# A change to a kernel

A Trainium2 kernel in raw Bass. Each change is traced through the code before it is run; then its result is given, and at the end why.

## The inputs

From the reference program:

~~~python
D_MODEL = 1024
BATCH = 1
SEQ = 256
DEPTH = 2
A_QK_DIM = 64
A_V_DIM = 2 * A_QK_DIM
A_WIDTH = D_MODEL // 2
A_HEADS = A_WIDTH // A_V_DIM
Q_BLOCK = 128
ROPE_THETA = 10000.0
POOL_WINDOWS = (2, 4, 8, 16)
B_WIDTH = D_MODEL // 2
POOL_GROUP = B_WIDTH // len(POOL_WINDOWS)
AB_IN = 3 * A_WIDTH + B_WIDTH
C_DIM = 128
C_HEADS = D_MODEL // C_DIM
C_IN = 4 * D_MODEL
CHUNK = 64
D_FF = ((8 * D_MODEL // 3 + 255) // 256) * 256
ALPHA = (2 * DEPTH) ** 0.25
BETA = (8 * DEPTH) ** -0.25
LN_EPS = 1e-5
N_AB = (DEPTH + 1) // 2
N_C = DEPTH // 2
kernel_name = "diffattn_pool_hgrn2_macaron_deepnorm"
_drawn_inputs = setup_inputs
def setup_inputs(seed: int = 0) -> dict:
    key = jax.random.key(seed)
    ks = jax.random.split(key, 20)
    def n(k, shape, s):
        return jax.random.normal(k, shape, jnp.float32) * s
    x = n(ks[0], (BATCH, SEQ, D_MODEL), 1.0)
    offsets = jax.random.randint(ks[1], (BATCH, 1), 0, 4096, dtype=jnp.int32)
    positions = offsets + jnp.arange(SEQ, dtype=jnp.int32)[None, :]
    return {
        "x": x,
        "positions": positions,
        "ln_gain": 1.0 + n(ks[2], (DEPTH, 3, D_MODEL), 0.05),
        "ln_bias": n(ks[3], (DEPTH, 3, D_MODEL), 0.02),
        "ffn1_w_in": n(ks[4], (DEPTH, D_MODEL, 2 * D_FF), D_MODEL ** -0.5),
        "ffn1_w_out": n(ks[5], (DEPTH, D_FF, D_MODEL), BETA * D_FF ** -0.5),
        "ffn2_w_in": n(ks[6], (DEPTH, D_MODEL, 2 * D_FF), D_MODEL ** -0.5),
        "ffn2_w_out": n(ks[7], (DEPTH, D_FF, D_MODEL), BETA * D_FF ** -0.5),
        "ab_w_in": n(ks[8], (N_AB, D_MODEL, AB_IN), D_MODEL ** -0.5),
        "ab_w_o": n(ks[9], (N_AB, A_WIDTH + B_WIDTH, D_MODEL), BETA * (A_WIDTH + B_WIDTH) ** -0.5),
        "diff_lambda": n(ks[10], (N_AB, 4, A_QK_DIM), 0.1),
        "diff_subln": 1.0 + n(ks[11], (N_AB, A_V_DIM), 0.05),
        "pool_w": n(ks[12], (N_AB, len(POOL_WINDOWS), POOL_GROUP, POOL_GROUP), POOL_GROUP ** -0.5),
        "pool_scale": 1.0 + n(ks[13], (N_AB, B_WIDTH), 0.1),
        "c_w_in": n(ks[14], (N_C, D_MODEL, C_IN), D_MODEL ** -0.5),
        "c_w_o": n(ks[15], (N_C, D_MODEL, D_MODEL), BETA * D_MODEL ** -0.5),
        "c_norm": 1.0 + n(ks[16], (N_C, C_DIM), 0.05),
        "hgrn_gamma": n(ks[17], (DEPTH, D_MODEL), 0.1),
    }
def setup_inputs(seed=0):
    import zlib
    import numpy as np
    out = dict(_drawn_inputs(seed))
    spreads = {}
    factors = {'diff_subln': 5.021, 'pool_scale': 2.676, 'c_norm': 5.266, 'hgrn_gamma': 8.0}
    for name, (base, spread) in spreads.items():
        noise = np.random.default_rng([zlib.crc32(name.encode()), seed]).standard_normal(out[name].shape)
        drawn = base * np.exp(spread * noise) if base else spread * noise
        out[name] = __import__('jax').numpy.asarray(drawn.astype(out[name].dtype))
    for name, factor in factors.items():
        out[name] = (out[name] * factor).astype(out[name].dtype)
    return out
~~~

## The kernel

This version passes the check below. Parts that the changes do not touch are left out, as marked.

~~~python
from contextlib import ExitStack
import concourse.bass as bass
from concourse import mybir
ALU = mybir.AluOpType
ACT = mybir.ActivationFunctionType
AX = mybir.AxisListType
F32 = mybir.dt.float32
F32R = mybir.dt.float32r
I32 = mybir.dt.int32
U8 = mybir.dt.uint8
P = 128
D = 1024
SEQ = 256
TT = SEQ // P
KB = D // P
# ... lines 16 to 22 left out
UNIT = 2048
RAW = 3
RING = 6
# ... lines 26 to 28 left out
DEPTH = 2
ALPHA = (2 * DEPTH) ** 0.25
LN_EPS = 1e-5
LAMBDA_INIT = 0.2
# ... lines 33 to 43 left out
ORDER = ("F0", "AB", "F1", "F2", "C", "F3")
def build(nc, x, positions, ln_gain, ln_bias, ffn1_w_in, ffn1_w_out, ffn2_w_in, ffn2_w_out, ab_w_in, ab_w_o,
          diff_lambda, diff_subln, pool_w, pool_scale, c_w_in, c_w_o, c_norm, hgrn_gamma, consts, out):
    with ExitStack() as ctx:
        def sb(name, shape, dt=F32):
            return ctx.enter_context(nc.sbuf_tensor(name, shape, dt))
        def sem(name):
            return ctx.enter_context(nc.semaphore(name))
        raw = sb("raw", [P, RAW, UNIT])
        w_hi = sb("w_hi", [P, RING, UNIT], F32R)
        w_lo = sb("w_lo", [P, RING, UNIT], F32R)
        x_tok = sb("x_tok", [P, TT, D])
        xT_hi = sb("xT_hi", [P, KB, SEQ], F32R)
        xT_lo = sb("xT_lo", [P, KB, SEQ], F32R)
        hT_hi = sb("hT_hi", [P, 2, 512], F32R)
        hT_lo = sb("hT_lo", [P, 2, 512], F32R)
        ffn_tok = sb("ffn_tok", [P, 2, TT, FC])
        ln_gb = sb("ln_gb", [P, 2, D])
        arena = sb("arena", [P, 8704])
        decay = sb("decay", [P, N_DECAY, P], F32R)
# ... lines 64 to 70 stand in the diff
        mhalf = sb("mhalf", [P, 8])
        cols = sb("cols", [P, 8])
        lam = sb("lam", [P, 8])
        sm_max = sb("sm_max", [P, TT, 2, 2])
        sm_sum = sb("sm_sum", [P, TT, 2, HEADS_A])
        sm_fac = sb("sm_fac", [P, TT, 4])
        eps_sum = sb("eps_sum", [P, TT, HEADS_A])
        pos_f = sb("pos_f", [P, TT])
        ssq = sb("ssq", [P, 2, 8])
        kq_own = sb("kq_own", [P, 2, TT, 2])
        pos_i = sb("pos_i", [P, TT], I32)
        psum = ctx.enter_context(nc.psum_tensor("psum", [P, 8, 512], F32))
        bank = [psum[:, i] for i in (0, 1, 4, 5, 2, 3, 6, 7)]
        pair = [psum[:, 2 * i:2 * i + 2] for i in (0, 2, 1, 3)]
        Y = [bank[0:2], bank[2:4]]
        G = bank[4:6]
# ... lines 87 to 94 left out
        y_done, var_ready, rstd_ready, x_ready = sem("y_done"), sem("var_ready"), sem("rstd_ready"), sem("x_ready")
        xT_done, xT_hi_ready, xT_lo_ready = sem("xT_done"), sem("xT_hi_ready"), sem("xT_lo_ready")
        dve_step, act_step, pool_step = sem("dve_step"), sem("act_step"), sem("pool_step")
        out_stored = sem("out_stored")
        S = {n: sem(n) for n in (
            "ab_tables_landed", "pool_tables_landed", "angles_ready", "sincos_ready", "lambda_products", "lambda_exps",
            "rope_done", "u_ready", "v_ready", "qkT_done", "qkT_ready",
            "scores_done", "maxima_ready", "probs_ready", "weights_ready", "weightsT_done", "weightsT_ready", "o_done",
            "eps_ready", "o_squares", "o_rms", "o_ready", "oT_done", "oT_hi", "oT_lo",
            "dT_done", "dT_ready", "poolT_done", "poolT_hi", "poolT_lo",
# ... lines 105 to 110 left out
        AB_CHUNKS = (0, 1, 2, 3)
# ... lines 112 to 116 left out
        for name, n in (("F0", FFN_UNITS), ("AB", 2 * len(AB_CHUNKS) + 4), ("F1", FFN_UNITS), ("F2", FFN_UNITS),
                        ("C", 2 * len(C_CHUNKS) + 4), ("F3", FFN_UNITS)):
            if name in ORDER:
# ... lines 120 to 125 left out
        NORMS = {"F0": (0, 0.5 / ALPHA), "AB": (1, 1.0 / ALPHA), "F1": (2, 0.5 / ALPHA),
                 "F2": (3, 0.5 / ALPHA), "C": (4, 1.0 / ALPHA), "F3": (5, 0.5 / ALPHA)}
        SILUS = {"F0": 0, "F1": 1, "F2": 2, "F3": 3}
        BEFORE_C = "F2" if "C" in ORDER else None
        BEFORE_AB = "F0" if "AB" in ORDER else None
        CHUNKS_BEFORE, n = {}, 0
        for name in ORDER:
# ... lines 133 to 136 left out
        for m, name in enumerate(ORDER):
            if name in FFN:
                kinds = "AB" + "ABO" * (NC - 1) + "Y"
            else:
                kinds = "AB" * len(AB_CHUNKS if name == "AB" else C_CHUNKS) + "OOOY"
            for kind in kinds:
# ... lines 143 to 148 left out
                else:
                    used_by.append((y_done, 4 * (m + 1), 0))
        block = ctx.enter_context(nc.Block())
        def region(a, *shape):
            n = 1
            for s in shape:
                n *= s
            v = arena[:, a:a + n]
            if len(shape) == 2:
                v = v.rearrange("p (a b) -> p a b", a=shape[0])
# ... lines 159 to 164 stand in the diff
        v_tok = region(1024, TT, 512)
        qk_rot = region(2048, 2, TT, 512)
        u_tok = region(2048, TT, 512)
        qT = region(4096, HEADS_A, SEQ)
        dT = region(5120, 4, SEQ)
# ... lines 170 to 179 left out
        wts = [ln_gb[:, 0, 0:256].rearrange("p (h k) -> p h k", h=2),
               ln_gb[:, 0, 512:1024].rearrange("p (h k) -> p h k", h=2)]
        wT = [ln_gb[:, 1, 0:256].rearrange("p (h b f) -> p h b f", h=2, b=1),
              ln_gb[:, 1, 512:1024].rearrange("p (h b f) -> p h b f", h=2, b=2)]
# ... lines 184 to 199 left out
        gam = region(1536, 2, D)
        lb_tmp = region(7168, D)
# ... lines 202 to 205 left out
        def _(sp):
            def load_gate_up(n, n_static, w, kh, c):
                load_halves(n, n_static, w, kh, 2, 0, c)
            def load_halves(n, n_static, w, kh, parts, g0, c):
                if not (type(n) is int and n < RAW):
                    sp.wait_ge(lo_ready, n - RAW + 1)
                dst = raw[:, n_static % RAW].rearrange("p (k g f) -> p k g f", k=4, g=2)
                src = w.rearrange("(k p) (g f) -> p k g f", p=P, g=parts)
                for g in range(2):
                    sp.dma_start(dst[:, :, g], src[:, 4 * kh:4 * kh + 4, g0 + g, bass.ds(c * FC, FC)]
                                 ).then_inc(raw_landed[n_static % RAW], 16)
            def load_rows(n, n_static, w, c):
                sp.wait_ge(lo_ready, n - RAW + 1)
                for k in range(2):
                    sp.dma_start(raw[:, n_static % RAW, k * D:(k + 1) * D], w[bass.ds((2 * c + k) * P, P), :]
                                 ).then_inc(raw_landed[n_static % RAW], 16)
            for name in ORDER:
                s0 = phases[name]
                if name in FFN:
# ... lines 225 to 228 left out
                    if s0 == 0:
                        sp.dma_start(x_tok[:, 1], x[0, P:2 * P]).then_inc(x_landed[1], 16)
# ... lines 231 to 233 left out
                    with sp.Fori(0, NPAIR) as i:
                        for par in range(2):
                            a = s0 + 5 + 3 * par
                            for kh in range(2):
                                load_gate_up(i * 6 + (a + kh), a + kh, wi, kh, i * 2 + (2 + par))
                            load_rows(i * 6 + (a + 2), a + 2, wo, i * 2 + (1 + par))
# ... lines 240 to 244 left out
                else:
                    w_in, w_out, order = ((ab_w_in[0], ab_w_o[0], AB_CHUNKS) if name == "AB"
                                          else (c_w_in[0], c_w_o[0], C_CHUNKS))
                    for j, c in enumerate(order):
                        for kh in range(2):
# ... lines 250 to 253 left out
                            sp.wait_ge(lo_ready, n - RAW + 1)
                            for k in range(0, 4, 2):
                                sp.dma_start(
                                    raw[:, n % RAW, k * 512:(k + 2) * 512].rearrange("p (k f) -> p k f", k=2),
                                    w_in.rearrange("(k p) f -> p k f", p=P)[:, 4 * kh + k:4 * kh + k + 2,
                                                                            c * 512:(c + 1) * 512]
                                ).then_inc(raw_landed[n % RAW], 16)
# ... lines 261 to 272 stand in the diff
            def step(ins):
                steps[0] += 1
                ins.then_inc(act_step, 1)
                act.wait_ge(act_step, steps[0])
            def split_hi(n, i=None):
                slot, use = n % RAW, n // RAW
                if n >= N_UNITS:
                    return
                if i is None:
                    act.wait_ge(raw_landed[slot], 32 * (use + 1))
# ... lines 283 to 285 left out
                else:
                    used, value, per_iteration = used_by[n - RING]
                    act.wait_ge(raw_landed[slot], i * (32 * RING // RAW) + 32 * (use + 1))
                    act.wait_ge(used, i * per_iteration + value)
                nc.scalar.copy(w_hi[:, n % RING], raw[:, slot]).then_inc(hi_ready, 1)
# ... lines 291 to 298 left out
            def ffn_hidT(name, c, par):
                act.wait_ge(hidT_done, c + (SILUS[name] * NH + 1))
                nc.scalar.copy(hT_hi[:, par], T[0]).then_inc(hidT_hi, 1)
            def ffn(name, m):
# ... lines 303 to 328 left out
                with act.Fori(0, NPAIR) as i:
                    for par in range(2):
                        n, c = s0 + 8 + 3 * par, i * 2 + (2 + par)
# ... lines 332 to 335 left out
                        ffn_hidT(name, c, par)
# ... lines 337 to 425 left out
            def mix_c(m):
# ... lines 427 to 429 left out
                for g in range(GROUPS):
                    par = g % 2
                    for slot, (j, t) in enumerate(SLOTS[g]):
# ... lines 433 to 446 left out
                        else:
# ... lines 448 to 451 left out
                            nc.scalar.copy(val[:, par, t], src[:, 0:256]).then_inc(S["val_ready"], 1)
# ... lines 453 to 486 left out
            def log_decay(g):
                par = g % 2
# ... lines 489 to 492 left out
                nc.scalar.copy(hT_hi[:, par].rearrange("p (t f) -> p t f", t=TT), logf).then_inc(S["logf_hi"], 1)
# ... lines 494 to 522 left out
            act.dma_start(x_tok[:, 0], x[0, 0:P]).then_inc(x_landed[0], 16)
# ... lines 524 to 527 left out
            for m, name in enumerate(ORDER):
# ... lines 529 to 535 left out
        def _(dve):
            steps = [0]
            def step(ins):
                steps[0] += 1
                ins.then_inc(dve_step, 1)
                dve.wait_ge(dve_step, steps[0])
            def split_lo(n, i=None):
# ... lines 543 to 545 left out
                nc.vector.tensor_tensor(w_lo[:, n % RING], raw[:, n % RAW], w_hi[:, n % RING].bitcast(F32),
                                        ALU.subtract).then_inc(lo_ready, 1)
            def xT_split(m, t):
                for h in range(2):
                    dve.wait_ge(xT_hi_ready, 4 * m + 2 * t + h + 1)
                    dst = (slice(None), slice(4 * h, 4 * h + 4), slice(t * P, (t + 1) * P))
                    nc.vector.tensor_tensor(xT_lo[dst], T[h].rearrange("p (k f) -> p k f", k=4),
                                            xT_hi[dst].bitcast(F32), ALU.subtract).then_inc(xT_lo_ready, 1)
            def norm_stats(name, t):
                n, factor = NORMS[name]
                y = Y if name in FFN else Y_MIX[name]
                for h in range(2):
                    dve.wait_ge(y_done, 4 * n + 2 * t + h + 1)
                    xs = x_tok[:, t, h * 512:(h + 1) * 512]
# ... lines 560 to 566 stand in the diff
                dve.wait_ge(gb_landed, 32 * (n + 1))
                for h in range(2):
                    xs = x_tok[:, t, h * 512:(h + 1) * 512]
                    ins = nc.vector.scalar_tensor_tensor(out=xs, in0=xs, scalar=mv[:, t, 0:1],
# ... lines 571 to 584 stand in the diff
                norm_scale(name, t)
            def ffn_hidden(name, t, g, nth, hid):
                dve.wait_ge(silu_ready, nth + (2 * SILUS[name] * NC + 1))
                nc.vector.tensor_tensor(hid, g[:, FC:2 * FC], ffn_tok[:, 0, t], ALU.mult).then_inc(hid_ready, 1)
            def ffn_hidT(name, c, par):
                dve.wait_ge(hidT_hi, c + (SILUS[name] * NH + 1))
                nc.vector.tensor_tensor(hT_lo[:, par], T[0], hT_hi[:, par].bitcast(F32),
                                        ALU.subtract).then_inc(hidT_lo, 1)
            def ffn(name, m):
# ... lines 594 to 598 left out
                if m:
                    norm(ORDER[m - 1], 1)
# ... lines 601 to 628 left out
                with dve.Fori(0, NPAIR) as i:
                    for par in range(2):
                        n, c = s0 + 8 + 3 * par, i * 2 + (2 + par)
# ... lines 632 to 635 left out
                        ffn_hidT(name, c, par)
                n, c = s0 + FFN_UNITS - 1, NC - 1
                if name == BEFORE_AB:
                    head_constants()
                split_lo(n)
                split_lo(n + 1)
                ffn_hidden(name, 0, G[0], c * 2, ffn_tok[:, 1, 0])
                split_lo(n + 2)
# ... lines 644 to 653 stand in the diff
                                        tile_half(hT_hi[:, 0], t).bitcast(F32), ALU.subtract).then_inc(hidT_lo, 1)
            def rope_tables():
                dve.wait_ge(S["ab_tables_landed"], 16 * 5)
                step(nc.vector.tensor_copy(pos_f[:], pos_i[:]))
                a3 = ang[:, 0].rearrange("p (t f) -> p t f", t=TT)
                for t in range(TT):
                    step(nc.vector.tensor_scalar(a3[:, t], invf, pos_f[:, t:t + 1], None, ALU.mult))
                step(nc.vector.tensor_scalar(ang[:, 1], ang[:, 0], 0.15915494309189535, ROUND, ALU.mult, ALU.add))
                step(nc.vector.tensor_scalar(ang[:, 2], ang[:, 1], ROUND, None, ALU.subtract))
                src = ang[:, 0]
                for part in (TWO_PI_1, TWO_PI_2, TWO_PI_3):
                    step(nc.vector.scalar_tensor_tensor(out=ang[:, 3], in0=ang[:, 2], scalar=-part, in1=src,
                                                        op0=ALU.mult, op1=ALU.add))
                    src = ang[:, 3]
                step(nc.vector.tensor_scalar(ang[:, 4], ang[:, 3], 3.1415925, -3.1415925, ALU.min, ALU.max))
                step(nc.vector.tensor_scalar(ang[:, 1], ang[:, 4], -1.0, None, ALU.mult))
                step(nc.vector.tensor_tensor(ang[:, 1], ang[:, 1], ang[:, 4], ALU.max))
                nc.vector.tensor_scalar(ang[:, 5], ang[:, 1], -1.0, 1.5707963267948966, ALU.mult, ALU.add
                                        ).then_inc(S["angles_ready"], 1)
                for a in range(2):
                    ins = nc.vector.tensor_tensor_reduce(out=ang[:, 2], in0=lamv[:, 2 * a], in1=lamv[:, 2 * a + 1],
                                                         scale=1.0, scalar=0.0, op0=ALU.mult, op1=ALU.add,
                                                         accum_out=lam[:, a:a + 1])
                    if a == 0:
                        step(ins)
                    else:
                        ins.then_inc(S["lambda_products"], 1)
            def head_constants():
                dve.wait_ge(S["lambda_exps"], 1)
                step(nc.vector.tensor_tensor(lam[:, 4:5], lam[:, 3:4], lam[:, 2:3], ALU.subtract))
                step(nc.vector.tensor_scalar(lam[:, 5:6], lam[:, 4:5], LAMBDA_INIT, None, ALU.subtract))
                factor = (1.0 - LAMBDA_INIT) * P ** 0.5
                step(nc.vector.tensor_scalar(cols[:, 0:1], cols[:, 0:1], factor, None, ALU.mult))
            def rope(i, t):
# ... lines 688 to 692 left out
                cs = sincos[:, 1, t].unsqueeze(1).to_broadcast([P, 8, 32])
                for a in range(2):
                    nc.vector.tensor_tensor(o[:, :, a], g[:, :, a], cs, ALU.mult)
                if 2 * t + i:
                    dve.wait_ge(S["rope_done"], 2 * t + i)
                for a in range(2):
                    ins = nc.vector.tensor_tensor(tmp[:, :, a], g[:, :, 1 - a], sn, ALU.mult)
                step(ins)
                nc.vector.tensor_tensor(o[:, :, 0], o[:, :, 0], tmp[:, :, 0], ALU.subtract)
                nc.vector.tensor_tensor(o[:, :, 1], o[:, :, 1], tmp[:, :, 1], ALU.add).then_inc(S["rope_done"], 1)
            def mix_ab(m):
                s0 = phases["AB"]
                xT_split(m, 0)
                norm(ORDER[m - 1], 1)
# ... lines 707 to 728 left out
                for g in range(4):
                    dve.wait_ge(S["poolT_hi"], 2 * (g // 2) + 2)
                    nc.vector.scalar_tensor_tensor(
                        out=xT_lo[:, 4 + g], in0=bank[4 + g // 2][:, (g % 2) * SEQ:(g % 2 + 1) * SEQ],
                        scalar=cols[:, 2 + g:3 + g], in1=xT_hi[:, 4 + g].bitcast(F32),
                        op0=ALU.mult, op1=ALU.subtract).then_inc(S["poolT_lo"], 1)
                split_lo(s0 + AHEAD + 8)
                split_lo(s0 + AHEAD + 9)
                for t in range(TT):
                    dve.wait_ge(S["o_rms"], t + 1)
                    nc.vector.tensor_tensor(o_tok[:, t].rearrange("p (h f) -> p h f", h=4),
                                            T[t].rearrange("p (h f) -> p h f", h=4),
                                            ssq[:, 1, 4 * t:4 * t + 4].unsqueeze(2).to_broadcast([P, 4, P]),
                                            ALU.mult).then_inc(S["o_ready"], 1)
                split_lo(s0 + AHEAD + 10)
                for t in range(TT):
                    dve.wait_ge(S["oT_hi"], t + 1)
                    nc.vector.scalar_tensor_tensor(
                        out=xT_lo[:, 0:4, t * P:(t + 1) * P], in0=bank[2 + t].rearrange("p (h f) -> p h f", h=4),
                        scalar=cols[:, 0:1], in1=xT_hi[:, 0:4, t * P:(t + 1) * P].bitcast(F32),
                        op0=ALU.mult, op1=ALU.subtract).then_inc(S["oT_lo"], 1)
# ... lines 750 to 761 left out
            def weights(it):
                hp, t = it // 2, it % 2
                hs = slice(2 * hp, 2 * hp + 2)
# ... lines 765 to 789 left out
            def lower_bound(part):
                cs = slice(part * 256, (part + 1) * 256)
# ... lines 792 to 797 left out
            def mix_c(m):
# ... lines 799 to 801 left out
                for g in range(GROUPS):
                    par = g % 2
                    for slot, (j, t) in enumerate(SLOTS[g]):
# ... lines 805 to 808 left out
                        if g == 0 and slot == 0:
                            dve.wait_ge(x_ready, 4 * m)
                            nc.vector.tensor_copy(ln_gb[:], gam).then_inc(S["bound_ready"], 1)
# ... lines 812 to 815 left out
                        if j == 0:
# ... lines 817 to 823 left out
                            nc.vector.scalar_tensor_tensor(out=f, in0=f, scalar=1e-18, in1=lb,
                                                           op0=ALU.max, op1=ALU.add).then_inc(S["f_ready"], 1)
                            for h in range(2):
                                hs = slice(h * P, (h + 1) * P)
# ... lines 828 to 865 left out
            def head_factors(hd):
# ... lines 867 to 869 left out
                nc.vector.tensor_tensor(fac[:, 0], fac[:, 0],
                                        bass.AP(a.tensor, a.offset, [a.ap[0], (3 * P, 2), (1, P)]), ALU.mult)
                for l, half in enumerate(LEVELS):
# ... lines 873 to 875 left out
                    o = bass.AP(a.tensor, a.offset, [a.ap[0], (2 * half, SEQ // (2 * half)), (2 * P + half, 2),
                                                     (1, half)])
                    ins = nc.vector.tensor_tensor(v, v, o, ALU.mult)
                    if l in (2, NL - 1):
                        ins.then_inc(S["factors_ready"], 1)
            def head_scores(hd):
                if hd:
                    dve.wait_ge(S["head_done"], hd)
                for t in range(TT):
                    own = kq_own[:, (hd // 2) % 2, t, hd % 2:hd % 2 + 1]
                    ins = nc.vector.tensor_scalar(scT[:, t], ident[:], own, None, ALU.mult)
                step(ins)
                lead = 4
                order = [(l, 0) for l in range(lead)]
                for l in range(NL):
                    order += [(l + lead, 0)] * (l + lead < NL) + [(l, 1)]
                written = {}
                for l, t in order:
# ... lines 894 to 905 left out
            def head_out(hd):
# ... lines 907 to 909 left out
                for t in range(TT):
                    col = 2 * (hd % 2) + t
                    nc.vector.scalar_tensor_tensor(
                        out=o_half[hd // 4][:, t, (hd % 4) * P:(hd % 4 + 1) * P], in0=bank[1][:, t * P:(t + 1) * P],
                        scalar=ssq[:, 1, col:col + 1], in1=gate[:, g % 2, t, (hd % 2) * P:(hd % 2 + 1) * P],
                        op0=ALU.mult, op1=ALU.mult).then_inc(S["head_ready"], 1)
            def oT_split(p):
# ... lines 917 to 919 left out
                nc.vector.scalar_tensor_tensor(out=dst, in0=bank[0], scalar=cols[:, 1:2], in1=src.bitcast(F32),
                                               op0=ALU.mult, op1=ALU.subtract).then_inc(S["headT_lo"], 1)
# ... lines 922 to 924 left out
            for m, name in enumerate(ORDER):
                if name == "AB":
                    mix_ab(m)
                elif name == "C":
# ... lines 929 to 935 stand in the diff
            def step(ins):
                steps[0] += 1
                ins.then_inc(pool_step, 1)
                pool.wait_ge(pool_step, steps[0])
            step(nc.gpsimd.memset(mhalf[:], -0.5))
            def load_gb(n):
                l, j = divmod(n, 3)
                for a, src in enumerate((ln_gain, ln_bias)):
                    pool.dma_start(ln_gb[:, a], src[l, j:j + 1].to_broadcast([P, D])).then_inc(gb_landed, 16)
# ... lines 945 to 952 stand in the diff
            with nc.allow_non_contiguous_dma(reason="a few columns of parameters"):
                pool.dma_start(causal[:], consts[:, C_CAUSAL:C_CAUSAL + P]).then_inc(S["ab_tables_landed"], 16)
                pool.dma_start(pos_i[:], positions[0].rearrange("(t p) -> p t", p=P)
                               ).then_inc(S["ab_tables_landed"], 16)
# ... lines 957 to 968 left out
            for n, name in enumerate(ORDER):
                if name == "AB":
                    for t in range(TT):
                        pool.wait_ge(S["eps_ready"], t + 1)
                        pool.wait_ge(S["o_squares"], t + 1)
                        step(nc.gpsimd.tensor_tensor(ssq[:, 0, 4 * t:4 * t + 4], ssq[:, 0, 4 * t:4 * t + 4],
                                                     eps_sum[:, t], ALU.add))
# ... lines 976 to 978 left out
                if name == "C":
                    for hd in range(8):
                        pool.wait_ge(S["head_squares"], 2 * hd + 2)
                        cs = slice(2 * (hd % 2), 2 * (hd % 2) + 2)
                        step(nc.gpsimd.tensor_scalar(ssq[:, 0, cs], ssq[:, 0, cs], 1.0 / P, LN_EPS,
                                                     ALU.mult, ALU.add))
                        nc.gpsimd.tensor_tensor(ssq[:, 1, cs], ssq[:, 0, cs], mhalf[:, 0:2], ALU.pow
                                                ).then_inc(S["head_rms"], 1)
                    load_gb(n)
                norm(n)
                pool.wait_ge(x_ready, 4 * (n + 1))
                if n + 1 < len(ORDER) and ORDER[n + 1] in FFN:
                    load_gb(n + 1)
                if name == "AB":
                    pool.dma_start(stage.rearrange("p a b -> p (a b)"), consts[:, C_DECAY:C_END]
                                   ).then_inc(S["c_tables_landed"], 16)
                    for l in range(2):
                        pool.dma_start(gam[:, l], hgrn_gamma[l:l + 1].to_broadcast([P, D])
                                       ).then_inc(S["gamma_landed"], 16)
        @block.tensor
        def _(pe):
            def xT(m, t):
                for h in range(2):
                    if m:
                        pe.wait_ge(x_ready, 4 * (m - 1) + 2 * t + h + 1)
                    elif h == 0:
                        pe.wait_ge(x_landed[t], 16)
                    if t:
                        pe.wait_ge(xT_lo_ready, 4 * m + h + 1)
                    for k in range(4):
                        ins = nc.tensor.transpose(T[h][:, k * P:(k + 1) * P],
                                                  x_tok[:, t, (4 * h + k) * P:(4 * h + k + 1) * P], ident[:])
                    ins.then_inc(xT_done, 1)
            def three_passes(dst, a_hi, a_lo, b_hi, b_lo, first, last):
                nc.tensor.matmul(dst, a_hi, b_hi, start=first, stop=False)
                nc.tensor.matmul(dst, a_hi, b_lo, start=False, stop=False)
                return nc.tensor.matmul(dst, a_lo, b_hi, start=False, stop=last)
            FIRST, SECOND = range(4), range(4, KB)
            def project(n, i, t, g, blocks=range(KB)):
                for kh in range(2):
                    kks = [kk for kk in blocks if kk // 4 == kh]
                    if not kks:
                        continue
                    pe.wait_ge(lo_ready, n + kh + 1 if i is None else i * RING + (n + kh + 1))
                    slot = (n + kh) % RING
                    for kk in kks:
                        k, ts = kk % 4, slice(t * P, (t + 1) * P)
                        ins = three_passes(g, xT_hi[:, kk, ts], xT_lo[:, kk, ts],
                                           w_hi[:, slot, k * 512:(k + 1) * 512], w_lo[:, slot, k * 512:(k + 1) * 512],
                                           kk == 0, kk == KB - 1)
                    if kk == KB - 1:
                        ins.then_inc(chunk_done[t], 1)
                    elif t == TT - 1 and kk == 3:
                        ins.then_inc(unit_used, 1)
# ... lines 1033 to 1062 stand in the diff
                for t, (nth, src) in zip(tiles, readings):
                    pe.wait_ge(hid_ready, nth + (2 * SILUS[name] * NC + 1))
                    for j in range(2):
                        ins = nc.tensor.transpose(T[0][:, j * SEQ + t * P:j * SEQ + (t + 1) * P],
                                                  src[:, j * P:(j + 1) * P], ident[:])
                ins.then_inc(hidT_done, 1)
            def ffn(name, m):
# ... lines 1070 to 1072 left out
                project(s0, None, 1, G[0])
                pe.wait_ge(hid_ready, hid + 2)
                project(s0 + 2, None, 1, G[1], FIRST)
                hidden_T(name, ((0, ffn_tok[:, 1, 0]), (2, ffn_tok[:, 1, 1])))
                project(s0 + 2, None, 1, G[1], SECOND)
                for t in range(TT):
                    down(name, s0 + 4, None, 0, 0, t, True, False)
                hidden_T(name, ((1, ffn_tok[:, 0, 0]), (3, ffn_tok[:, 0, 1])))
                with pe.Fori(0, NPAIR) as i:
                    for par in range(2):
                        n, c = s0 + 5 + 3 * par, i * 2 + (2 + par)
                        for t in range(TT):
                            pe.wait_ge(hid_ready, c * 2 + (hid - 1 + t))
                            project(n, i, t, G[t])
                        for t in range(TT):
                            down(name, n + 2, i, c - 1, (1 + par) % 2, t, False, False)
# ... lines 1089 to 1091 left out
                project(a, None, 0, G[0])
                pe.wait_ge(hid_ready, c * 2 + hid)
                project(a, None, 1, G[1], FIRST)
                down(name, a + 2, None, c - 1, 1, 0, False, False, (0,))
                hidden_T(name, ((c * 2, ffn_tok[:, 1, 0]),), (0,))
                down(name, a + 2, None, c - 1, 1, 0, False, False, (1,))
                down(name, a + 3, None, c, 0, 0, False, True)
                project(a, None, 1, G[1], SECOND)
# ... lines 1100 to 1109 stand in the diff
                def scores(it):
                    hp, t = it // 2, it % 2
                    if it >= 2:
                        pe.wait_ge(S["weightsT_ready"], it - 1)
                    for h in range(2):
                        for c in range(2):
                            rs = slice(64 * c, 64 * c + 64)
# ... lines 1117 to 1128 left out
                def outputs(it):
                    hp, t = it // 2, it % 2
                    pe.wait_ge(S["weightsT_ready"], it + 1)
                    for h in range(2):
                        hs = slice((2 * hp + h) * P, (2 * hp + h + 1) * P)
                        for kb in range(t + 1):
                            ins = nc.tensor.matmul(T[t][:, hs], wT[t][:, h, kb], v_tok[:, kb, hs],
# ... lines 1136 to 1138 left out
                def out_rows(t, i, ks=(0, 1), hs=(0, 1)):
                    j = OUT_UNITS["AB"][i]
                    ts = slice(t * P, (t + 1) * P)
                    rows(u0 + i, None, t, lambda k: xT_hi[:, 2 * j + k, ts], lambda k: xT_lo[:, 2 * j + k, ts],
                         i == 0, i == 3, t == TT - 1, Y_MIX["AB"], ks, hs)
                first_chunks(m, s0)
                for j in range(2):
                    pe.wait_ge(S["rope_done"], j + 1)
                    project(s0 + 2 * j, None, 1, G[j])
                pe.wait_ge(S["rope_done"], 3)
                project(s0 + 4, None, 0, G[0])
# ... lines 1150 to 1155 left out
                project(s0 + 4, None, 1, G[1])
# ... lines 1157 to 1160 left out
                project(s0 + 6, None, 0, G[0], FIRST)
                weights_T(0)
                project(s0 + 6, None, 0, G[0], SECOND)
# ... lines 1164 to 1166 left out
                project(s0 + 6, None, 1, G[1], FIRST)
                weights_T(1)
                project(s0 + 6, None, 1, G[1], SECOND)
# ... lines 1170 to 1172 left out
                for g in range(4):
                    dst, us = bank[4 + g // 2][:, (g % 2) * SEQ:(g % 2 + 1) * SEQ], slice(g * P, (g + 1) * P)
# ... lines 1175 to 1284 left out
            def head_kqT(hd):
                g, hs = hd // 2, slice((hd % 2) * P, (hd % 2 + 1) * P)
# ... lines 1287 to 1299 left out
            def head_exponents(hd):
                g, hs = hd // 2, slice((hd % 2) * P, (hd % 2 + 1) * P)
# ... lines 1302 to 1313 left out
            def head_levels(hd):
                g, hs = hd // 2, slice((hd % 2) * P, (hd % 2 + 1) * P)
# ... lines 1316 to 1332 left out
            def head_outputs(hd):
                g, hs = hd // 2, slice((hd % 2) * P, (hd % 2 + 1) * P)
# ... lines 1335 to 1405 left out
~~~

## The check

Each version is built for the chip and then run in the instruction-level simulator with its race detector on. The run must end, and the outputs must be finite and agree with the reference within bounds. A version can fail by a data race, a semaphore race, a deadlock, NaN or inf, wrong values, a read of memory that it has not written, or a refusal by the build. The simulator fills memory that was never written with NaN and refuses most reads of bytes that still belong to an earlier tile.

## Change 1, to the kernel above

~~~diff
--- before.py
+++ after.py
@@ -64,7 +64,7 @@
         level_mask = sb("level_mask", [P, NL, P], U8)
         ident = sb("ident", [P, P])
         causal = sb("causal", [P, P])
-        stats = sb("stats", [P, TT, 2, 6])
+        stats = sb("stats", [P, TT, 4, 6])
         mv = sb("mv", [P, TT, 2])
         veps = sb("veps", [P, TT])
         rstd = sb("rstd", [P, TT])
@@ -159,6 +159,9 @@
             if len(shape) == 3:
                 v = v.rearrange("p (a b c) -> p a b c", a=shape[0], b=shape[1])
             return v
+        def columns(parts):
+            w = D // parts
+            return [slice(i * w, (i + 1) * w) for i in range(parts)]
         def tile_half(a, t):
             return a.rearrange("p (j t f) -> p j t f", j=2, t=TT)[:, :, t]
         kT = region(0, HEADS_A, SEQ)
@@ -261,12 +264,13 @@
                     for i, m in enumerate(OUT_UNITS[name]):
                         n = s0 + 2 * len(order) + i
                         load_rows(n, n, w_out, m)
-            for t in range(TT):
-                for h in range(2):
-                    sp.wait_ge(x_ready, 4 * len(ORDER) - 3 + 2 * t + h)
-                    sp.dma_start(out[0, t * P:(t + 1) * P, h * 512:(h + 1) * 512],
-                                 x_tok[:, t, h * 512:(h + 1) * 512]).then_inc(out_stored, 16)
-            sp.wait_ge(out_stored, 16 * 4)
+            scaled = 4 * len(ORDER) - 4
+            for t, parts in ((0, 2), (1, 4)):
+                for cs in columns(parts):
+                    scaled += 1
+                    sp.wait_ge(x_ready, scaled)
+                    sp.dma_start(out[0, t * P:(t + 1) * P, cs], x_tok[:, t, cs]).then_inc(out_stored, 16)
+            sp.wait_ge(out_stored, 16 * 6)
         @block.scalar
         def _(act):
             steps = [0]
@@ -560,7 +564,26 @@
                     step(nc.vector.scalar_tensor_tensor(out=xs, in0=y[t][h], scalar=factor, in1=xs,
                                                         op0=ALU.mult, op1=ALU.add))
                     step(nc.vector.bn_stats(stats[:, t, h], xs))
-                nc.vector.bn_aggr(mv[:, t], stats[:, t].rearrange("p a b -> p (a b)")).then_inc(var_ready, 1)
+                variance(t, 2)
+            def variance(t, parts):
+                step(nc.vector.bn_aggr(mv[:, t], stats[:, t, 0:parts].rearrange("p a b -> p (a b)")))
+                nc.vector.tensor_scalar(veps[:, t:t + 1], mv[:, t, 1:2], 1.0, LN_EPS / ALPHA ** 2, ALU.mult, ALU.add
+                                        ).then_inc(var_ready, 1)
+            def final_norm(name, t):
+                n, factor = NORMS[name]
+                for c, cs in enumerate(columns(4)):
+                    if c != 1:
+                        dve.wait_ge(y_done, 4 * n + 3 + c // 2 + c // 3)
+                        ys = slice(0, 512) if c == 0 else cs
+                        xs = x_tok[:, t, ys]
+                        y = Y[t][c // 2][:, 256 * (c % 2):256 * (c % 2) + ys.stop - ys.start]
+                        step(nc.vector.scalar_tensor_tensor(out=xs, in0=y, scalar=factor, in1=xs,
+                                                            op0=ALU.mult, op1=ALU.add))
+                    ins = nc.vector.bn_stats(stats[:, t, c], x_tok[:, t, cs])
+                step(ins)
+                variance(t, 4)
+                norm_gain(name, t)
+                norm_scale(name, t, columns(4))
             def norm_gain(name, t):
                 n = NORMS[name][0]
                 dve.wait_ge(var_ready, 2 * n + t + 1)
@@ -571,14 +594,12 @@
                                                          in1=ln_gb[:, 0, h * 512:(h + 1) * 512],
                                                          op0=ALU.subtract, op1=ALU.mult)
                 step(ins)
-            def norm_scale(name, t):
+            def norm_scale(name, t, parts=columns(2)):
                 n = NORMS[name][0]
                 dve.wait_ge(rstd_ready, 2 * n + t + 1)
-                for h in range(2):
-                    xs = x_tok[:, t, h * 512:(h + 1) * 512]
-                    nc.vector.scalar_tensor_tensor(out=xs, in0=xs, scalar=rstd[:, t:t + 1],
-                                                   in1=ln_gb[:, 1, h * 512:(h + 1) * 512],
-                                                   op0=ALU.mult, op1=ALU.add).then_inc(x_ready, 1)
+                for cs in parts:
+                    nc.vector.scalar_tensor_tensor(out=x_tok[:, t, cs], in0=x_tok[:, t, cs], scalar=rstd[:, t:t + 1],
+                                                   in1=ln_gb[:, 1, cs], op0=ALU.mult, op1=ALU.add).then_inc(x_ready, 1)
             def norm(name, t):
                 norm_stats(name, t)
                 norm_gain(name, t)
@@ -644,10 +665,11 @@
                 last_hidT(name, 0)
                 split_lo(n + 3)
                 norm_stats(name, 0)
+                norm_gain(name, 0)
                 ffn_hidden(name, 1, G[1], c * 2 + 1, ffn_tok[:, 1, 1])
-                norm_gain(name, 0)
+                norm_scale(name, 0, columns(2)[:1])
                 last_hidT(name, 1)
-                norm_scale(name, 0)
+                norm_scale(name, 0, columns(2)[1:])
             def last_hidT(name, t):
                 dve.wait_ge(hidT_hi, NC + t + SILUS[name] * NH)
                 nc.vector.tensor_tensor(tile_half(hT_lo[:, 0], t), tile_half(T[0], t),
@@ -929,7 +951,7 @@
                     mix_c(m)
                 else:
                     ffn(name, m)
-            norm(ORDER[-1], 1)
+            final_norm(ORDER[-1], 1)
         @block.gpsimd
         def _(pool):
             steps = [0]
@@ -945,8 +967,6 @@
             def norm(n):
                 for t in range(TT):
                     pool.wait_ge(var_ready, 2 * n + t + 1)
-                    step(nc.gpsimd.tensor_scalar(veps[:, t:t + 1], mv[:, t, 1:2], 1.0, LN_EPS / ALPHA ** 2,
-                                                 ALU.mult, ALU.add))
                     nc.gpsimd.tensor_tensor(rstd[:, t:t + 1], veps[:, t:t + 1], mhalf[:, 0:1], ALU.pow
                                             ).then_inc(rstd_ready, 1)
             pool.wait_ge(x_landed[TT - 1], 16)
@@ -1033,30 +1053,33 @@
             def first_chunks(m, n):
                 if m == 0:
                     xT(0, 0)
-                pe.wait_ge(xT_lo_ready, 4 * m + 2)
-                project(n, None, 0, G[0])
+                for h, blocks in enumerate((FIRST, SECOND)):
+                    pe.wait_ge(xT_lo_ready, 4 * m + 1 + h)
+                    project(n, None, 0, G[0], blocks)
                 project(n + 2, None, 0, G[1], FIRST)
                 xT(m, 1)
                 project(n + 2, None, 0, G[1], SECOND)
                 pe.wait_ge(xT_lo_ready, 4 * m + 4)
-            def rows(n, i, t, a_hi, a_lo, first, last, free, y=Y, ks=(0, 1), hs=(0, 1)):
+            def rows(n, i, t, a_hi, a_lo, first, last, free, y=Y, ks=(0, 1), hs=(0, 1), quarters=False):
                 pe.wait_ge(lo_ready, n + 1 if i is None else i * RING + (n + 1))
                 slot = n % RING
-                order = [(k, h) for h in hs for k in range(2)] if last else [(k, h) for k in ks for h in range(2)]
-                for k, h in order:
-                    cs = slice(k * D + h * 512, k * D + (h + 1) * 512)
-                    ins = three_passes(y[t][h], a_hi(k), a_lo(k), w_hi[:, slot, cs], w_lo[:, slot, cs],
-                                       first and k == 0, last and k == 1)
+                parts = [(h, 0, 512) for h in hs] if not quarters else [(h, q, 256) for h in hs for q in (0, 256)]
+                order = [(k, p) for p in parts for k in range(2)] if last else [(k, p) for k in ks for p in parts]
+                for k, (h, q, w) in order:
+                    cs = slice(k * D + h * 512 + q, k * D + h * 512 + q + w)
+                    ins = three_passes(y[t][h][:, q:q + w], a_hi(k), a_lo(k), w_hi[:, slot, cs], w_lo[:, slot, cs],
+                                       first and k == 0, last and k == 1 and q + w == 512)
                     if last and k == 1:
                         ins.then_inc(y_done, 1)
                 if free and not last and 1 in ks:
                     ins.then_inc(unit_used, 1)
-            def down(name, n, i, c, par, t, first, last, ks=(0, 1), hs=(0, 1)):
+            def down(name, n, i, c, par, t, first, last, ks=(0, 1), hs=(0, 1), quarters=False):
                 if t == 0 or last_chunk(c):
                     pe.wait_ge(hidT_lo, c + (SILUS[name] * NH + 1) + (t if last_chunk(c) else 0))
                 o = t * P
                 rows(n, i, t, lambda k: hT_hi[:, par, k * SEQ + o:k * SEQ + o + P],
-                     lambda k: hT_lo[:, par, k * SEQ + o:k * SEQ + o + P], first, last, t == TT - 1, ks=ks, hs=hs)
+                     lambda k: hT_lo[:, par, k * SEQ + o:k * SEQ + o + P], first, last, t == TT - 1, ks=ks, hs=hs,
+                     quarters=quarters)
             def last_chunk(c):
                 return type(c) is int and c == NC - 1
             def hidden_T(name, readings, tiles=(0, 1)):
@@ -1100,10 +1123,11 @@
                 down(name, a + 2, None, c - 1, 1, 1, False, False, (0,))
                 hidden_T(name, ((c * 2 + 1, ffn_tok[:, 1, 1]),), (1,))
                 down(name, a + 2, None, c - 1, 1, 1, False, False, (1,))
+                ends = m + 1 == len(ORDER)
                 down(name, a + 3, None, c, 0, 1, False, True, hs=(0,))
-                if m + 1 < len(ORDER):
+                if not ends:
                     xT(m + 1, 0)
-                down(name, a + 3, None, c, 0, 1, False, True, hs=(1,))
+                down(name, a + 3, None, c, 0, 1, False, True, hs=(1,), quarters=ends)
             def mix_ab(m):
                 s0 = phases["AB"]
                 u0 = s0 + 2 * len(AB_CHUNKS)
~~~

### Trace

1. The hunks, in order.
- `stats` grows from [P, TT, 2, 6] to [P, TT, 4, 6].
- New helper `columns(parts)`.
- SP stores: tile 0 in 2 parts, tile 1 in 4; waits on `x_ready`; `out_stored` awaited at 96.
- DVE: `variance` runs `bn_aggr` under `step`, writes `veps`, increments `var_ready`; new `final_norm` reads `Y[1]`, waits on `y_done`.
- `norm_scale` takes column parts; one `x_ready` increment each.
- DVE FFN tail: `norm_gain` moves ahead of `ffn_hidden`; `norm_scale(name, 0)` is split around `last_hidT(name, 1)`.
- `final_norm` replaces the last `norm`.
- Pool loses its `veps` instruction.
- PE `first_chunks`: the first projection is split into FIRST and SECOND with `xT_lo_ready` waits.
- `rows`, `down`: `quarters`; the last `down` of F3 writes `y[1][1]` in two 256-column parts, each incrementing `y_done`.

2. PSUM layout. `bank = [psum[:, i] for i in (0, 1, 4, 5, 2, 3, 6, 7)]` and `Y = [bank[0:2], bank[2:4]]`, so `Y[1][0]` is `psum[:, 4]` and `Y[1][1]` is `psum[:, 5]`. Each is 512 fp32 columns on all 128 partitions: one whole 2 KiB bank.

3. PE in F3 (m = 5, n = 5, `ends` true). `y_done` stands at 20 after five phases. `down(..., 0, False, True)` for t = 0 gives 21 and 22. `hs=(0,)` for t = 1 gives 23 (bank 4 finished). With `quarters`, parts are (1, 0, 256) and (1, 256, 256), and the order is k = 0, 1 of the first part, then k = 0, 1 of the second. The first part ends with `then_inc(y_done, 1)` giving 24. Six further matmuls into `psum[:, 5][:, 256:512]` follow with no wait between, and give 25. `used_by` waits of `4 * (m + 1)` for earlier phases are unaffected, since only F3 gains an increment.

4. DVE `final_norm`, t = 1. The wait is `4 * n + 3 + c // 2 + c // 3`.
- c = 0: waits 23, `ys` = 0:512, reads `Y[1][0][:, 0:512]`, bank 4, finished. PE may be writing bank 5, another bank.
- c = 1: only `bn_stats` on columns 256:512, written under `step` at c = 0.
- c = 2: waits 24, reads `Y[1][1][:, 0:256]`.
- c = 3: waits 25, reads `Y[1][1][:, 256:512]`.
The indices match the columns of `x_tok`, and every read of bytes follows the write of those bytes.

5. Is the c = 2 read kept apart from the second part's matmuls? The read is released at 24, the moment the first part completes. PE then runs `three_passes(y[t][h][:, q:q + w], ...)` with q = 256 into the same bank 5, partitions 0 to 127. `rows` waits only on `lo_ready` at its top, so PE waits on nothing from DVE, and DVE does not wait for 25 before c = 2. The columns are disjoint, but the Trainium skill, "PSUM — Partial Sum Buffer", states that a TensorE write and a VectorE read in one bank and quadrant collide whether or not the bytes are the same, and that PSUM must be guarded by bank. No semaphore orders these two accesses: a bank conflict on `psum[:, 5]`.

6. The flags of the quartered group. `first` is False, so no `start` clears bits in bank 5; both parts accumulate onto the sums begun by `down(name, s0 + 4, ..., True, False)`. `stop` is `last and k == 1 and q + w == 512`, so only the second part carries it, and the c = 2 read falls while the group is still open. The same skill page says the last-matmul flag has no observable effect on hardware and that a synchronised read of a partial sum is allowed. How the builder treats such a read is not printed, and the finding of step 5 does not rest on it. For ordinary parts q + w is 512, so `stop` is as before.

7. `x_ready` and the stores. Before F3's norm the count is 20. Tile 0 gives 21 and 22, tile 1 gives 23 to 26. `scaled` starts at 20 and waits 21, 22, then 23 to 26, each for the matching column slice, and DVE increments them in queue order. Six DMAs give 96. Pool's `pool.wait_ge(x_ready, 24)` is met and nothing follows it for the last n. This closes.

8. `variance` and `veps`. `bn_aggr` is now under `step`, so the `tensor_scalar` reads a finished `mv`. `var_ready` still rises once per tile, and pool's `pow` reads `veps` after `pool.wait_ge(var_ready, 2 * n + t + 1)`. The overwrite of `veps[:, t]` in the next norm follows DVE's `wait_ge(rstd_ready, 2 * n + t + 1)` in the earlier `norm_scale`, and `rstd_ready` rides on that `pow`. The removed pool block takes one `pool_step` wait with it; `mhalf` has its own `step`. `stats[:, t, 0:2]` is 12 contiguous values, written by `norm_stats`; slots 2 and 3 are read only with `parts` = 4, after `step(ins)` on the fourth `bn_stats`. The four groups hold 256 columns each.

9. The DVE tail reorder. `norm_gain` waits on `var_ready` (own engine) and `gb_landed` at 32·(n + 1), whose load depends on the previous phase's `x_ready` or on pool work before this norm; none needs `ffn_hidden(name, 1)`. `norm_scale` first half waits on `rstd_ready`, which pool gives after `var_ready`. The second half follows `last_hidT(name, 1)`, which needs `hidT_hi` from `hidden_T(..., (1,))`; that needs `hid_ready`, given earlier. PE's `xT(m + 1, 0)` comes after that `hidden_T` and waits 4m + 1, 4m + 2 on `x_ready`, so no cycle forms. It writes `T[0]` after `down` has waited on `hidT_lo` for tile 1, and `T[1]` after the second half. The repeated `rstd_ready` wait is already met.

10. `first_chunks`, m = 1. The waits are 5 then 6 on `xT_lo_ready`. `xT_split(m, 0)` gives 5 for blocks 0 to 3 and 6 for blocks 4 to 7, each after `xT_hi_ready`. FIRST reads blocks 0 to 3 only and writes `G[0]`; with t = 0 it increments nothing, and SECOND increments `chunk_done[0]` at kk = 7 as before. The definition of `T` and some readers of `G[0]` in the mixers are left out, so whether the earlier start on `G[0]` meets an old reader is not shown.

11. Weighing. Counts, indices and values agree, and no deadlock appears. One fault stands: the DVE read of `Y[1][1][:, 0:256]` after `y_done` 24 is unordered with the PE writes to `Y[1][1][:, 256:512]` in the same bank. The missing order holds on every schedule, and it is met at the very end of F3. The forecast is a PSUM bank conflict reported as a data race; a pass would require a detector that judges PSUM by bytes alone.

Verdict before the run: it fails with a data race (chance of passing: 17 in 100).

### Result

The version failed with a data race.

~~~text
PsumBankConflict: PSUM bank conflict (core 0): DVE READ(psum) and the earlier PE WRITE(psum) both use PSUM bank 5, partitions 0-31, and nothing orders them: the earlier instruction is PE instruction #4570 and engine DVE is only synchronized with PE instructions through #4564.
Prior Instruction I-6639 :  PE Matmult out=[dt.float32@psum_set+2816:[[4096, 128], [1, 256]]] in=[dt.float32r@w_hi_set+3840:[[12288, 128], [1, 256]], dt.float32r@hT_lo_set+384:[[1024, 128], [1, 128]]] start_tensor_calc=False stop_tensor_calc=True tile_size=(128, 128) tile_position=(0, 0)  update:S[y_done]++1
Current Instruction I-3049 : DVE TensorScalarPtr wait:S[y_done]>=24 out=[dt.float32@x_tok_set+1536:[[2048, 128], [1, 256]]] in=[dt.float32@psum_set+2560:[[4096, 128], [1, 256]], 0.35355339059327373, dt.float32@x_tok_set+1536:[[2048, 128], [1, 256]]] op0=AluOpType.mult reverse0=False op1=AluOpType.add reverse1=False apply_transpose=False is_tensor_scalar_addr=False is_scalar_tensor_tensor=True is_tensor_tensor_scan=False negate_second_output=False  update:S[dve_step]++1
~~~

## Trying a fix

Step 5 of the trace found this fault. Offset 2560 is `Y[1][1][:, 0:256]`, read after `y_done` 24; offset 2816 is columns 256:512 of bank 5. PE #4570 is six matmuls past #4564. The read must wait until PE has finished the bank.

~~~diff
--- before.py
+++ after.py
@@ -574,5 +574,5 @@
                 for c, cs in enumerate(columns(4)):
                     if c != 1:
-                        dve.wait_ge(y_done, 4 * n + 3 + c // 2 + c // 3)
+                        dve.wait_ge(y_done, 4 * n + 3 + c // 2)
                         ys = slice(0, 512) if c == 0 else cs
                         xs = x_tok[:, t, ys]
@@ -1128,5 +1128,5 @@
                 if not ends:
                     xT(m + 1, 0)
-                down(name, a + 3, None, c, 0, 1, False, True, hs=(1,), quarters=ends)
+                down(name, a + 3, None, c, 0, 1, False, True, hs=(1,))
             def mix_ab(m):
                 s0 = phases["AB"]
~~~

Bank 5 is now written in full-width passes, and `y_done` reaches 24 only with the last of them. DVE waits 23 for bank 4 and 24 for both quarters of bank 5, so no wait asks for a missing 25. Quartered statistics, scaling and stores stay, with six increments of `out_stored`. The risk is a fault in that tail or in left-out lines that this conflict hid; the printed counts for the tail agree. Chance of passing: 90 in 100.

The patched version passed the check.

The run confirms a cure: the read at c = 2 now follows the last matmul into its bank, and that order satisfies the bank rule. By the bank rule alone, the sentence that the read must wait until PE has finished the bank is too strict: a wait that held the second part's matmuls until the read was done would also have ordered the two, though the read would still fall while the group of step 6 is open. It gives up the part of the change that wrote this bank in quarters, and the overlap of that read with the second part; the `quarters` branch stays unused. Quartered statistics, scaling and stores remain, with no hunk tested alone; the patched version was not run on a chip.

## Why change 1 failed

The deciding rule is in the Trainium skill, "PSUM — Partial Sum Buffer": two engines must be kept apart by bank and quadrant, even on disjoint columns. By that page an overlap on a chip raises `PSUM_COLLISION`, and the colliding read mostly returns wrong data (not run on a chip). Before the change, `norm_stats` waited with `dve.wait_ge(y_done, 4 * n + 2 * t + h + 1)`, and that increment rode on the bank's last matmul.

The trace in hindsight. Step 5 decided it, on the counts of steps 2 to 4. One phrase in step 5 is false: "PE waits on nothing from DVE". `lo_ready` and `hidT_lo` are both DVE increments; both waits stand before the first part, so the finding holds. Step 6 left open how the builder treats a read of an open group: the failing version was built and run as far as the conflict, and the patched version no longer makes such a read. Step 10 left the readers of `G[0]` open because some of those lines are left out; the patched version keeps the split `first_chunks` and passes, so the simulator finds no race there. The trace named no second fault, and the runs showed none.

To carry over. When a matmul output is split into column parts so that VectorE can start earlier, map each part to its PSUM bank, and check that semaphores order the read against every matmul into that bank and quadrant, not only those into the columns read: each must either be finished before the read or wait for it.
